# A change to a kernel

A Trainium2 kernel in raw Bass. Each change is traced through the code before it is run; then its result is given, and at the end why.

## The inputs

From the reference program:

~~~python
D_MODEL = 1024
BATCH = 1
SEQ = 512
DEPTH = 2
HEAD_DIM = 64
NSA_Q_HEADS = 6
NSA_KV_HEADS = 2
NSA_HPG = NSA_Q_HEADS // NSA_KV_HEADS
NSA_WIDTH = NSA_Q_HEADS * HEAD_DIM
N_BRANCH = 3
NSA_KV_COLS = N_BRANCH * 2 * NSA_KV_HEADS * HEAD_DIM
CMP_BLOCK = 32
CMP_STRIDE = 16
CMP_HIDDEN = 64
SEL_BLOCK = 64
SEL_TOP_N = 16
WINDOW = 512
FORCE_SCORE = 1.0e4
GLA_HEADS = 6
GLA_DK = 32
GLA_DV = 64
GLA_WIDTH = GLA_HEADS * GLA_DV
GLA_GATE_RANK = 16
GLA_GATE_NORM = 16.0
GLA_CHUNK = 64
POOL_WINDOWS = (2, 4, 8, 16)
POOL_GROUPS = 4
POOL_GROUP = 64
POOL_WIDTH = POOL_GROUPS * POOL_GROUP
MIX_WIDTH = NSA_WIDTH + GLA_WIDTH + POOL_WIDTH
SPLIT_SIZES = (NSA_WIDTH, NSA_KV_COLS, NSA_Q_HEADS * N_BRANCH,
               GLA_HEADS * GLA_DK, GLA_HEADS * GLA_DK, GLA_WIDTH, GLA_GATE_RANK, GLA_WIDTH,
               POOL_WIDTH)
P_IN = sum(SPLIT_SIZES)
D_FF = 4 * D_MODEL
ROPE_THETA = 500000.0
ROPE_DIM = HEAD_DIM // 4
Q_BLOCK = 128
SEL_Q_BLOCK = 32
LN_EPS = 1e-5
NA_QC = 16
def setup_inputs(seed=0):
    out = dict(first_inputs(seed))
    for name, value in second_inputs(seed + 1).items():
        if name != "x":
            out[name + "_2"] = value
    return out
def setup_inputs(seed=0):
    import zlib
    import numpy as np
    out = dict(_drawn_inputs(seed))
    spreads = {}
    factors = {'cmp_pos': 8.815,
     'gla_w_gate2': 2.931,
     'gla_b_gate': 8.0,
     'gla_norm_g': 22.282,
     'pool_scale': 25.904,
     'b_sink_2': 8.0}
    for name, (base, spread) in spreads.items():
        noise = np.random.default_rng([zlib.crc32(name.encode()), seed]).standard_normal(out[name].shape)
        drawn = base * np.exp(spread * noise) if base else spread * noise
        out[name] = __import__('jax').numpy.asarray(drawn.astype(out[name].dtype))
    for name, factor in factors.items():
        out[name] = (out[name] * factor).astype(out[name].dtype)
    return out
~~~

## The kernel

This version passes the check below. Parts that the changes do not touch are left out, as marked.

~~~python
from contextlib import ExitStack, contextmanager
import numpy as np
import concourse.bass as bass
from concourse import mybir
F32 = mybir.dt.float32
F32R = mybir.dt.float32r
ALU = mybir.AluOpType
ACT = mybir.ActivationFunctionType
AX = mybir.AxisListType
P = 128
S = 512
D = 1024
DC = D // P
# ... lines 14 to 62 left out
TILES4 = dict(tile=4, used0=1, used1=1, used4=1, used5=1)
# ... lines 64 to 74 left out
def together(width, lag=None):
    order = []
    for k in range(DC + (lag or 0)):
        if k < DC:
            order += [(t, k) for t in range(width)]
        if lag is not None and k >= lag:
# ... lines 81 to 91 left out
    at, due = 0, []
# ... lines 93 to 114 left out
def plan_n(order):
    dense = woven(N_PROJ, N_PART, lambda d: False, order)
    next(dense)
    at = moved = 0
    def take(n):
# ... lines 120 to 125 left out
        for _ in range(n):
# ... lines 127 to 130 left out
            yield from PLACED.get(at, ())
# ... lines 132 to 222 left out
class Count:
# ... lines 224 to 230 left out
    def at(self, name, back=0, div=1, mult=1):
        v = (self.n.get(name, 0) // div - back) * mult
        for i, per in self.loops:
            k = per.get(name, 0) // div * mult
            if k:
                v = i * k + v
        return v
    def tick(self, name, k=1):
        self.n[name] = self.n.get(name, 0) + k
# ... lines 240 to 249 left out
    def wait(self, sem, k=1):
        self.tick(sem.name, k)
        self.eng.wait_ge(sem, self.at(sem.name))
    @contextmanager
    def loop(self, rounds, **per):
        if rounds == 1:
            yield 0
            return
        start = dict(self.n)
        with self.eng.Fori(0, rounds) as i:
            self.loops.append((i, per))
            yield i
            self.loops.pop()
        did = {k: v - start.get(k, 0) for k, v in self.n.items() if v != start.get(k, 0)}
        assert did == per, f"one round adds {did}"
        for k, v in per.items():
            self.n[k] += v * (rounds - 1)
def build(nc, stream, x_t, p_t, small, vecs, tab1, tab_a, tab_b, consts, out):
    n_units = stream.shape[0]
    with ExitStack() as ctx:
        place = [16512]
        def at(name, shape, dt=F32, offset=None):
            size = int(np.prod(shape[1:])) * 4
            if offset is None:
                offset = place[0]
                place[0] += (size + 31) // 32 * 32
            return nc.alloc_sbuf_tensor_at(name, shape, dt, offset=offset)
# ... lines 277 to 289 left out
        sq = [at(f"sq{i}", [P, S]) for i in range(2)]
        tmp = [at(f"tmp{i}", [P, S]) for i in range(2)]
        prod = [at(f"prod{i}", [P, S]) for i in range(2)]
        acc = at("acc", [P, S])
# ... lines 294 to 296 left out
        ones = at("ones", [P, P])
# ... lines 298 to 361 left out
        bank = [ctx.enter_context(nc.psum_tensor(f"bank{i}", [P, S], F32)) for i in range(8)]
# ... lines 363 to 366 left out
        unit_done = sem("unit_done")
# ... lines 368 to 370 left out
        sq_done, acc_done = sem("sq_done"), sem("acc_done")
        z_added = sem("z_added")
        gate_made, pair_made = sem("gate_made"), sem("pair_made")
        stat_done, pre_done = sem("stat_done"), sem("pre_done")
# ... lines 375 to 434 left out
        def b_ropes(qc):
            return sum(n[0] != "v" for n in B_TILES[:B_TILES.index(f"q{qc}") + 1])
        def b_scores(s, g):
            return scb[s % 3][:, g, (3 - len(b_blocks(s))) * P:3 * P]
        block = ctx.enter_context(nc.Block())
        @block.sync
        def _(sp):
            c = Count(sp)
            for n in range(n_units):
                if n == 1:
                    sp.wait_ge(h_in[2], 16)
                if n in APART:
                    sp.dma_start(raw_apart[:, :], stream[n, :, :]).then_inc(apart_in, 16)
                    continue
                if n >= 4:
                    held = max(u for u in range(n) if u not in APART and in_ring(u) == in_ring(n) - 4)
                    sp.wait_ge(unit_done, held + 1)
                sp.dma_start(raw_of(n)[:, :], stream[n, :, :]).then_inc(raw_in[in_ring(n) % 4], 16)
            for k in range(DC):
                sp.wait_ge(h_ready, 7 * DC + k + 1)
                sp.dma_start(out[k], h[:, k, :]).then_inc(out_done, 16)
            sp.wait_ge(out_done, 16 * DC)
        @block.gpsimd
        def _(pool):
            c = Count(pool)
            pool.dma_start(ident[:, :], consts[0]).then_inc(consts_in, 16)
            pool.dma_start(ones[:, :], consts[1]).then_inc(consts_in, 16)
            pool.dma_start(vec[:, :], vecs).then_inc(consts_in, 16)
            pool.memset(eps[:, 0:1], LN_EPS).then_inc(pool_step, 1)
            pool.memset(eps[:, 1:2], RMS_EPS).then_inc(pool_step, 1)
            c.tick("pool_step", 2)
            def acc_read():
                k = c.n.get("stats", 0)
# ... lines 468 to 483 stand in the diff
                    b = c.next_tile()
                    if m == 0:
                        pool.wait_ge(bank_free[b], c.at(f"used{b}"))
                    if m:
                        pool.wait_ge(bank_free[b], c.at(f"used{b}"))
                        pool.tensor_tensor(acc[:, :], h[:, 0, :] if m == 1 else acc[:, :], h[:, m, :],
                                           ALU.add).then_inc(z_added, 1)
                        c.wait(z_added)
                c.next_tile()
            def link(ins):
                ins.then_inc(pool_step, 1)
                c.wait(pool_step)
            def window_sums(k):
                a, b = acc[:, :], rs_in[:, :]
                src = proj[:, PU + k, :]
                cur, nxt, w, res = src, a, 1, {}
                for _ in range(2 + 2 * k):
                    pool.tensor_copy(nxt[:, 0:w], cur[:, 0:w])
                    link(pool.tensor_tensor(nxt[:, w:S], cur[:, w:S], cur[:, 0:S - w], ALU.add))
                    w *= 2
                    res[w] = nxt
                    cur, nxt = nxt, b if nxt is a else a
                for e in range(2):
                    r = slice(e * HD, e * HD + HD)
                    ins = pool.tensor_tensor(win[r, :], res[(2, 4, 8, 16)[2 * k + e]][r, :],
                                             tb1[r, T_ICNT + k * S:T_ICNT + k * S + S], ALU.mult)
                link(ins)
                pool.tensor_tensor(src, win[:, :], src, ALU.subtract).then_inc(pooled, 1)
                c.wait(pooled)
            def first_mixers(order):
                c.start(banks_first)
                for stage, k in plan_n(order):
                    if stage == "unit" and k < N_PROJ:
                        b = c.next_tile()
                        if k in ROPED:
# ... lines 519 to 523 left out
                            pool.tensor_tensor(ap, ap, rt, ALU.add).then_inc(rope_done, 1)
# ... lines 525 to 529 left out
            def after(units_):
                pool.wait_ge(unit_done, units_)
# ... lines 532 to 547 left out
            def rope(ap, sin):
                k = c.n.get("rope", 0)
                rt = prod[k % 2][:, :]
                pool.wait_ge(bank_free[c.b], c.at(f"used{c.b}"))
                link(pool.tensor_tensor(rt, rt, sin, ALU.mult))
                pool.tensor_tensor(ap, ap, rt, ALU.add).then_inc(rotated, 1)
                c.tick("rope")
            def ropes_a():
                c.start(banks_mixer)
                for stage, k in plan_a():
                    if stage == "unit" and k < A_NEED:
                        c.next_tile()
                        if k % A_TILES < A_QK:
                            rope(aq[k // A_TILES % 2][:, k % A_TILES, :], tba[:, A_SIN:A_SIN + S])
                    elif stage == "part":
                        c.next_tile()
            def ropes_b():
                c.start(banks_mixer)
                for stage, k in plan_b():
                    if stage == "unit" and k < len(B_TILES):
                        c.next_tile()
                        if B_TILES[k][0] != "v":
                            rope(b_home(k)[:, :], tbb[:, B_SIN:B_SIN + S])
                    elif stage == "part":
                        c.next_tile()
            for layer in range(DEPTH):
                square_sums()
                u += ffn
                after(u)
                tb, tab = ((tba, tab_a), (tbb, tab_b))[layer]
                pool.dma_start(tb[:, 0:2 * S], tab[:, 0:2 * S]).then_inc(tab_in, 16)
                pool.dma_start(tb[:, 2 * S:], tab[:, 2 * S:]).then_inc(mask_in, 16)
                c.start(banks_gated)
                c.skip_tiles(2 * FF2C + DC)
                c.wait(trig_ready)
                if layer == 0:
                    ropes_a()
# ... lines 585 to 591 stand in the diff
                square_sums()
                u += ffn + ple
                c.start(banks_gated)
                c.skip_tiles(2 * FF2C + DC)
                c.start(banks_embed)
                c.skip_tiles(DC)
                square_sums()
            assert u == n_units, (u, n_units)
        @block.tensor
        def _(pe):
            c = Count(pe)
            def piece(dst, u, col, src, kc, start, stop):
                hi, lo = wh[u % 4][:, col:col + P], low_of(u)[:, col:col + P]
                pe.matmul(dst, hi, src[:, kc, 0, :], start=start, stop=False)
                pe.matmul(dst, hi, src[:, kc, 1, :], start=False, stop=False)
                return pe.matmul(dst, lo, src[:, kc, 0, :], start=False, stop=stop)
            def free_tile():
                b = c.next_tile()
                if c.n[f"used{b}"] > 1:
                    pe.wait_ge(bank_free[b], c.at(f"used{b}", back=1))
                return bank[b][:, :]
            def unit(dst, src, chunks, start, stop, ready=None):
                pe.wait_ge(split_done, c.at("unit") + 1)
                for j, kc in enumerate(chunks):
                    if ready is not None:
                        c.wait(ready)
                    mm = piece(dst, c.n.get("unit", 0), kc % 8 * P, src, kc, start and j == 0,
                               stop and j == len(chunks) - 1)
                mm.then_inc(unit_done, 1)
                c.tick("unit")
            def tile(src, spread=(range(8),), ready=None):
                dst = free_tile()
                for n, chunks in enumerate(spread):
                    unit(dst, src, chunks, n == 0, n == len(spread) - 1, ready=ready)
            def tiles_of(n, src, spread=(range(8),), ready=None):
                for k in range(4):
                    tile(src, spread, *((ready,) if k == 0 else ()))
                with c.loop(n // 4 - 1, unit=4 * len(spread), **TILES4):
                    for k in range(4):
                        tile(src, spread)
            def first_tiles(order, summed=True, before=None):
                u, dst = c.n["unit"], {}
                for t, kc in order:
                    if t == 0:
                        if kc == 7 and summed:
                            pre_sum()
                        c.wait(x_ready)
                    if kc == 0:
                        if before is not None:
                            before(t)
                        dst[t] = free_tile()
                        pe.wait_ge(split_done, u + t + 1)
                    mm = piece(dst[t], u + t, kc * P, x, kc, kc == 0, kc == 7)
                    if kc == 7:
                        mm.then_inc(unit_done, 1)
                        c.tick("unit")
            def read_all():
                pe.wait_ge(bank_free[c.b], c.at(f"used{c.b}"))
                if c.n.get("pairs", 0):
                    pe.wait_ge(ot_ready, c.n["pairs"])
            def stat(added, n, last, made=None):
                c.wait(added, n)
                pe.matmul(bank[2][:, :], ones[:, :], acc[:, :], start=True, stop=False)
                if made is None:
                    read_all()
                else:
                    c.wait(made, DC)
                pe.matmul(bank[2][:, :], ones[:, :], last, start=False, stop=True).then_inc(stat_done, 1)
            def stat_z():
# ... lines 661 to 666 stand in the diff
                    pe.matmul(bank[3][:, :], ones[:, :], sq[k % 2][:, :], start=k == 0,
                              stop=k == DC - 1).then_inc(sq_used, 1)
                c.tick("sq_used", DC)
            def pre_sum():
                c.tick("sq_made", DC)
                c.wait(sq_used, DC)
                pe.matmul(bank[3][:, :], ones[:, :], acc[:, :], start=True, stop=True).then_inc(pre_done, 1)
            def turn(groups, banks=(4, 5)):
                for g in groups:
                    k, n = c.n.get("turn", 0), len(banks)
                    if k >= n:
                        pe.wait_ge(turn_read, c.at("turn", back=n - 1))
                    for i, (dst, src) in enumerate(g):
                        mm = pe.transpose(dst(bank[banks[k % n]]), src, ident[:src.shape[0], :src.shape[0]])
                    mm.then_inc(turned, 1)
                    c.tick("turn")
            def ds():
                for n in range(8):
                    t, half = n // 2, n % 2
                    r = slice(half * 64, half * 64 + 64)
                    for hh in range(6):
                        gi, q = hh // 4, hh % 4
                        mm = pe.matmul(bank[(2, 3, 6, 7)[half * 2 + gi]][q * 32:q * 32 + 32, n // 2 * HD:n // 2 * HD + HD],
                                       gt[2][r, :, :].rearrange("p a s -> p (a s)")[:, t * 192 + hh * 32:t * 192 + hh * 32 + 32],
                                       gv_t(r, t, hh), start=True, stop=True, skip_group_check=True)
                mm.then_inc(ds_done, 1)
            def inside(t):
                ts = slice(t * P, t * P + P)
                for hh in range(6):
                    r = slice(hh % 4 * 32, hh % 4 * 32 + 32)
                    mm = pe.matmul(bank[(2, 3, 6, 7)[hh % 4]][:, hh // 4 * P:hh // 4 * P + P],
                                   gt[1][r, hh // 4, ts], proj[r, (GQ, GQX)[hh // 4], ts],
                                   start=True, stop=True, skip_group_check=True)
                mm.then_inc(am_done, 1)
# ... lines 701 to 747 left out
            def group_bank1():
                if c.n.get("group1", 0):
# ... lines 750 to 813 left out
            def dense_n(layer, n, order):
# ... lines 815 to 832 left out
                if m < N_PROJ and j == 7 or m >= N_PROJ and n % 8 == 7:
                    mm.then_inc(unit_done, 1)
# ... lines 835 to 839 left out
            def rest_n(layer):
                for m in range(DC):
                    dst = free_tile()
                    for j in range(DC - N_PART):
# ... lines 844 to 849 left out
                        if at_ % 8 == 7:
                            mm.then_inc(unit_done, 1)
# ... lines 852 to 855 left out
            for layer in range(DEPTH):
                unit0[0] = c.n.get("unit", 0)
                order = BY_TWO if layer else []
                c.start(banks_first)
                for stage, k in plan_n(order):
# ... lines 861 to 885 left out
                    elif stage == "read_norm":
# ... lines 887 to 889 left out
                        pe.matmul(bank[6][:, :], tb1[:, T_B64:T_B64 + P], sq[0][:, :], start=True, stop=True).then_inc(go_stat, 1)
# ... lines 891 to 909 left out
                for half in range(2):
                    if half == 0:
# ... lines 912 to 914 left out
                        with c.loop(3, unit=4, **TILES4):
# ... lines 916 to 922 left out
            def ffn2():
# ... lines 924 to 927 left out
                with c.loop(FF2C // 2 - 2, unit=4, **TILES4):
# ... lines 929 to 931 left out
            def dense(n, n_tiles, part, o, outs0):
# ... lines 933 to 950 left out
                if own and kc == 7 or not own and n % 8 == 7:
                    mm.then_inc(unit_done, 1)
# ... lines 953 to 955 left out
            def rest(part, n_chunks, o, outs0):
                for m in range(DC):
# ... lines 958 to 965 left out
                    if at_ % 8 == 7:
                        mm.then_inc(unit_done, 1)
# ... lines 968 to 970 left out
            def group_bank():
                if c.n.get("group", 0):
# ... lines 973 to 1046 left out
                    g, k = divmod(j, 2) if nb == 2 else (i, j)
                    mm = pe.transpose(dst[:, chunk(j)], b_scores(s, g)[:, chunk(k)], ident[:, :])
                mm.then_inc(grp_done, 1)
            def values_b(s):
                qc, t = divmod(s, QT)
                nb = len(b_blocks(s))
                pe.wait_ge(grp_read, c.n["group"])
                if t == 0:
                    pe.wait_ge(o_lo, 4 + qc)
                if s == 0:
                    evicted(4)
                for k, kt in enumerate(b_blocks(s)):
                    for g in range(2):
                        mm = pe.matmul(bank[7][rows(g), chunk(t)], bv[qc // 4][:, kt, rows(g)], ptb[:, chunk(nb * g + k)],
                                       start=k == 0, stop=k == nb - 1, skip_group_check=True)
                mm.then_inc(v_done, 1)
            def mixer_b():
                unit0[0] = c.n["unit"]
                c.start(banks_mixer)
                for stage, k in plan_b():
                    if stage == "dense":
                        dense(k, len(B_TILES), B_PART, bo, 4)
                    elif stage == "turn":
                        evicted(k)
                        turn_values(bvs)
                    elif stage == "scores":
                        scores_b(k)
                    elif stage == "blocks":
                        blocks_b(*k)
                    elif stage == "values":
                        values_b(k)
                rest(B_PART, DC, bo, 4)
            for layer in range(DEPTH):
                ffn2()
# ... lines 1081 to 1089 stand in the diff
                    pe.wait_ge(split_done, c.n["unit"] + 1)
                    for j, b in enumerate(EMB_BANKS[n]):
                        pe.wait_ge(bank_free[b], c.n[f"used{b}"])
                        if n == 1 and j >= 2:
                            pe.wait_ge(emb_read, 8 * layer + j - 1)
                        for kc in range(2):
                            mm = piece(bank[b][:, :], c.n["unit"], j * 256 + kc * P, px, kc, kc == 0, kc == 1)
                        if j < 3:
                            mm.then_inc(emb_made, 1)
                        else:
                            mm.then_inc(unit_done, 1)
                            c.tick("unit")
                        if n == j == 0:
                            stat_sq()
                c.start(banks_embed)
                first_tiles(GATED, before=lambda t: pe.wait_ge(emb_read, 8 * layer + 3 + t))
                pe.wait_ge(emb_read, 8 * layer + 7)
                for k in range(4):
                    tile(x)
                stat_sq()
        @block.scalar
        def _(act):
            c = Count(act)
            def split(k=1):
                for _ in range(k):
                    n = c.n.get("split", 0)
                    if n < n_units:
                        if n in APART:
                            c.wait(apart_in, 16)
                        else:
                            act.wait_ge(raw_in[in_ring(n) % 4], c.at("ring", back=-1, div=4, mult=16))
                            c.tick("ring")
                        act.activation(wh[n % 4][:, :], raw_of(n)[:, :], ACT.Copy).then_inc(hi_done, 1)
                        c.tick("split")
            def split_after(d, counts):
                split(counts[d] if d < len(counts) else 1)
# ... lines 1126 to 1131 left out
            def square(k):
                n = c.n.get("sqm", 0)
                if n >= 2:
                    act.wait_ge(sq_used, n - 1)
                act.activation(sq[k % 2][:, :], h[:, k, :], ACT.Square).then_inc(sq_made, 1)
                c.tick("sqm")
            def layer_norm(g, b, to_x, after=None):
                c.tick("stat_done")
# ... lines 1140 to 1144 left out
                for k in range(DC):
# ... lines 1146 to 1150 left out
                    act.activation(h[:, k, :], prod[k % 2][:, :], ACT.Identity, bias=bias).then_inc(affine, 1)
                    if after is not None:
                        after(k)
            def pre_chunk(g, k, ready):
                c.wait(ready)
                act.activation(x[:, k, 0, :], h[:, k, :], ACT.Copy, scale=vec[:, g + k:g + k + 1]).then_inc(x_hi, 1)
                square(k)
                if k == 1:
                    split()
            def unit_over():
                if c.n.get("begun", 0):
                    c.n["begun"] -= 1
                else:
                    c.wait(unit_done)
            def pre_rstd():
                c.wait(unit_done)
                split()
                c.tick("begun")
                c.tick("sq_used", DC)
                c.wait(pre_done)
                rstd(bank[3][:, :], 1, rs_in)
            def rms_pre(g, then=None):
                for k in range(DC):
                    pre_chunk(g, k, h_ready)
                    if then is not None:
                        then(k)
                pre_rstd()
            def rms_post():
                c.wait(stat_done)
                rstd(bank[2][:, :], 1)
            def tile_square(n):
                for k in range(n):
                    c.wait(unit_done)
                    if k < n - 1:
# ... lines 1185 to 1194 stand in the diff
                act.preload_act_table_set("natural_log_exp_and_others")
            for k in range(4):
                act.dma_start(h[:, 2 * k:2 * k + 2, :],
                              x_t[2 * k * P:2 * k * P + 2 * P].rearrange("(c p) t -> p c t", p=P)).then_inc(h_in[k], 16)
            log_exp()
            split()
            act.wait_ge(pool_step, 2)
            for k in range(DC):
                if k % 2 == 0:
                    act.wait_ge(h_in[k // 2], 16)
                act.activation(x[:, k, 0, :], h[:, k, :], ACT.Copy).then_inc(x_hi, 1)
            split(2)
            act.wait_ge(consts_in, 48)
            for layer in range(DEPTH):
                def gate_log(i):
                    w, bg = (128, 64)[i], V_BG + 2 * layer + i
                    c.wait(z_done)
                    link(act.activation(gt[0][0:w, i, :], bank[6 + i][0:w, :], ACT.Abs, bias=vec[0:w, bg:bg + 1]))
                    link(act.activation(gt[0][0:w, i, :], gt[0][0:w, i, :], ACT.Exp, scale=-1.0))
                    act.activation(gt[0][0:w, i, :], gt[0][0:w, i, :], ACT.Ln, bias=1.0).then_inc(gk_act, 1)
                def grow(i):
                    w = (128, 64)[i]
                    c.wait(gk_done)
                    act.activation(gt[2][0:w, i, :], gt[0][0:w, i, :], ACT.Exp, scale=1.0 / 16).then_inc(gla_exp, 1)
                    act.activation(gt[1][0:w, i, :], gt[0][0:w, i, :], ACT.Exp, scale=-1.0 / 16).then_inc(gla_exp, 1)
                def end_exp(i):
                    w = (128, 64)[i]
                    c.wait(gk_done)
                    act.activation(gt[0][0:w, i, :], gt[0][0:w, i, :], ACT.Exp, scale=1.0 / 16).then_inc(gla_exp, 1)
                def silu(k):
                    if k:
                        c.wait(go_out)
                    link(act.activation(prod[0][:, :], proj[:, GO + k, :], ACT.Exp, scale=-1.0))
                    link(act.activation(prod[0][:, :], prod[0][:, :], ACT.Ln, bias=1.0))
                    act.activation(prod[0][:, :], prod[0][:, :], ACT.Exp, scale=-1.0).then_inc(go_silu, 1)
# ... lines 1230 to 1249 left out
                for stage, k in plan_n(BY_TWO if layer else []):
                    if stage == "unit":
                        c.wait(unit_done)
                        if k < N_PROJ:
                            c.next_tile()
                        split()
# ... lines 1256 to 1268 left out
                    elif stage == "hidden" and k == 1:
                        c.wait(cmp_bias)
                        act.activation(hid[:, :, 0:N_CMP], sq[1][:, 64:128].rearrange("p (a n) -> p a n", a=2)[:, :, 0:N_CMP],
# ... lines 1272 to 1274 left out
                    elif stage == "read_sq":
                        c.wait(go_copied)
                        act.activation(sq[0][:, :], tmp[0][:, :], ACT.Square).then_inc(go_sq, 1)
# ... lines 1278 to 1303 left out
                for k in range(DC - N_PART):
                    c.wait(unit_done)
                    split()
                c.skip_tiles(DC)
                layer_norm(V_LN + 32 * layer, V_LN + 32 * layer + 8, True)
                def up4(i):
                    for k in range(4):
                        c.wait(unit_done)
                        b = c.next_tile()
                        act.activation(tmp[k % 2][:, :], bank[b][:, :], ACT.Relu).then_inc(relu_done, 1)
                        split()
                        act.wait_ge(bank_free[b], c.at(f"used{b}"))
                        act.activation(mid[:, i * 4 + k, 0, :], prod[k % 2][:, :], ACT.Copy).then_inc(mid_hi, 1)
                c.start(banks_up)
                for half in range(2):
                    up4(0)
                    with c.loop(3, split=4, ring=4, unit_done=4, **TILES4) as i:
                        up4(i + 1)
                    with c.loop(2, split=8, ring=8, unit_done=8, **TILES4):
                        for k in range(4):
                            for _ in range(2):
                                c.wait(unit_done)
                                split()
                            c.next_tile()
                layer_norm(V_LN + 32 * layer + 16, V_LN + 32 * layer + 24, layer == 0,
                           None if layer == 0 else lambda k: pre_chunk(V_RMS, k, affine))
            def ffn2(embed=False):
                def two(i, counts=()):
                    for k in range(2):
                        unit_over()
                        b = c.next_tile()
                        split_after(2 * k, counts)
                        act.wait_ge(bank_free[b], c.at(f"used{b}"))
                        act.activation(tmp[k][:, :], tmp[k][:, :], ACT.Silu).then_inc(gate_made, 1)
                        c.wait(unit_done)
                        c.next_tile()
                        split_after(2 * k + 1, counts)
                        c.wait(pair_made)
                        act.activation(mid[:, i * 2 + k, 0, :], prod[k][:, :], ACT.Copy).then_inc(mid_hi, 1)
                c.start(banks_gated)
                two(0, AFTER_NORM)
                two(1)
                with c.loop(FF2C // 2 - 2, split=4, ring=4, unit_done=4, pair_made=2, **TILES4) as i:
                    two(i + 2)
                log_exp()
                if embed:
                    c.wait(p_in, 16)
# ... lines 1351 to 1359 stand in the diff
                    ended = (m + 1) * n_units % 8 == 0
# ... lines 1361 to 1367 stand in the diff
                act.wait_ge(v_done, 4 * (n + 1))
                act.activation(dst, src, ACT.Copy).then_inc(o_hi, 1)
            def exps_a(s):
                act.wait_ge(m_ready, s + 1)
                for g in range(2):
                    sc = sca[s % 2][:, g, :]
                    act.activation(sc, sc, ACT.Exp, bias=nms[:, s % 3, g:g + 1], scale=0.125,
                                   accum_out=dns[:, s % 3, g:g + 1]).then_inc(e_done, 1)
            def mixer_a():
                c.start(banks_mixer)
                for stage, k in plan_a():
                    if stage == "unit":
                        unit_over()
                        if k < A_NEED:
                            c.next_tile()
                        split_after(k, AFTER_NORM)
                    elif stage == "part":
                        c.next_tile()
                    elif stage == "turn":
                        c.tick("group")
                        act.wait_ge(grp_done, c.n["group"])
                        act.activation(av[k // A_TILES % 2][:, :, k % A_TILES - A_QK, :],
                                       bank[6][:, :].rearrange("p (t d) -> p t d", t=QT), ACT.Copy).then_inc(grp_read, 1)
                    elif stage == "exps":
                        exps_a(k)
                    elif stage == "blocks":
                        s, i = k
                        c.tick("group")
                        if i < 2:
                            act.wait_ge(grp_done, c.n["group"])
                            if s:
                                act.wait_ge(v_done, s)
                            act.activation(pta[:, i * S:i * S + S], bank[6][:, :], ACT.Copy).then_inc(grp_read, 1)
                    elif stage == "out":
# ... lines 1402 to 1436 left out
            for layer in range(DEPTH):
# ... lines 1438 to 1450 left out
                def emb_out(n, j):
                    if j < 3:
                        act.wait_ge(emb_made, 6 * layer + 3 * n + j + 1)
                    else:
                        c.wait(unit_done)
                    act.activation(emb[:, 4 * n + j, :], bank[EMB_BANKS[n][j]][:, :], ACT.Copy).then_inc(emb_read, 1)
                    if j == 3:
                        split()
                def embeds(k):
                    for n, j in {0: [(0, 2)], 1: [(0, 3)], 2: [(1, 0), (1, 1)], 3: [(1, 2), (1, 3)]}.get(k, []):
# ... lines 1461 to 1466 left out
                for k in range(DC):
# ... lines 1468 to 1471 left out
                    act.activation(tmp[k % 2][:, :], tmp[k % 2][:, :], ACT.Sigmoid).then_inc(gate_made, 1)
# ... lines 1473 to 1475 left out
                    square_of(y[:, k, :])
# ... lines 1477 to 1480 left out
        def _(dve):
            c = Count(dve)
            def split(k=1):
                for _ in range(k):
                    n = c.n.get("hi_done", 0)
                    if n < n_units:
# ... lines 1487 to 1489 left out
            def split_after(d, counts):
                split(counts[d] if d < len(counts) else 1)
# ... lines 1492 to 1499 left out
            def layer_norm(g, to_x, after=None):
                c.wait(stat_done)
# ... lines 1502 to 1514 left out
                for k in range(DC):
# ... lines 1516 to 1521 left out
                    elif after is not None:
                        after(k)
            def low_part(g, k):
# ... lines 1525 to 1527 left out
                if k:
                    both = 2 if k == 1 else 1
                    c.wait(sq_made, both)
                    dve.tensor_tensor(acc[:, :], sq[0][:, :] if k == 1 else acc[:, :], sq[k % 2][:, :],
                                      ALU.add).then_inc(sq_used, both)
                    c.wait(sq_used, both)
                if k == 1:
                    split()
            def residual(g, pre=None, then=None):
# ... lines 1537 to 1540 left out
                def add(k):
                    c.wait(part_made)
                    dve.tensor_tensor(h[:, k, :], h[:, k, :], prod[k % 2][:, :], ALU.add).then_inc(h_ready, 1)
                part(0)
                add(0)
                part(1)
                for k in range(DC):
                    if k + 1 < DC:
                        add(k + 1)
                    if k + 2 < DC:
                        part(k + 2)
                    if pre is not None:
                        low_part(pre, k)
                    if then is not None:
                        then(k)
                if pre is not None:
                    begin()
            def unit_over():
                if c.n.get("begun", 0):
                    c.n["begun"] -= 1
                else:
                    c.wait(unit_done)
            def begin():
                c.wait(unit_done)
                split()
# ... lines 1566 to 1570 left out
            def copy_tile_sq(dst, n):
                for k in range(n):
                    c.wait(unit_done)
                    if k < n - 1:
                        split()
                c.wait(sq_done)
                free(dve.tensor_copy(dst, bank[c.peek()][:, :]))
                split()
            def turned_into(dst, src, banks=(4, 5)):
                c.wait(turned)
                k = c.n.get("turn", 0)
                dve.tensor_copy(dst, src(bank[banks[k % len(banks)]])).then_inc(turn_read, 1)
                c.tick("turn")
            def gate_sum(layer, i):
# ... lines 1585 to 1589 left out
                link(dve.tensor_scalar(tmp[i][0:w, :], bank[6 + i][0:w, :], vec[0:w, bg:bg + 1], 0.0, ALU.add, ALU.min))
                link(dve.tensor_tensor(tmp[i][0:w, :], tmp[i][0:w, :], gt[0][0:w, i, :], ALU.subtract))
                dve.tensor_tensor_scan(gt[0][0:w, i, :], tb1[0:w, T_RESET:T_RESET + S], tmp[i][0:w, :], 0.0,
                                       ALU.mult, ALU.add).then_inc(gk_done, 1)
# ... lines 1594 to 1614 left out
            def states():
                link(dve.memset(st_gla[:, 0, :, :], 0.0))
                c.wait(ds_done)
                for n in range(7):
                    for gi, w in enumerate((128, 64)):
                        ins = dve.scalar_tensor_tensor(
                            st_gla[0:w, n + 1, gi, :], st_gla[0:w, n, gi, :], prod[1][0:w, gi * 8 + n:gi * 8 + n + 1],
                            bank[(2, 3, 6, 7)[n % 2 * 2 + gi]][0:w, n // 2 * HD:n // 2 * HD + HD], ALU.mult, ALU.add)
# ... lines 1623 to 1645 left out
            def hidden(k):
                z, u, t = (sq[1][:, i * 64:i * 64 + 64].rearrange("p (a n) -> p a n", a=2) for i in range(3))
                if k == 0:
# ... lines 1649 to 1651 left out
                    for kind in range(2):
                        ins = dve.tensor_scalar(z[:, kind, 0:N_CMP], bank[5][:, kind * 32:kind * 32 + N_CMP],
                                                cmpb[:, kind:kind + 1], None, ALU.add)
                    link(ins)
                    link(dve.tensor_tensor(t[:, :, 0:N_CMP], z[:, :, 0:N_CMP], z[:, :, 0:N_CMP], ALU.mult))
                    link(dve.tensor_scalar(t[:, :, 0:N_CMP], t[:, :, 0:N_CMP], 0.044715, 1.0, ALU.mult, ALU.add))
                    dve.tensor_tensor(u[:, :, 0:N_CMP], t[:, :, 0:N_CMP], z[:, :, 0:N_CMP], ALU.mult).then_inc(cmp_bias, 1)
                if k == 2:
                    dve.memset(hid[:, :, N_CMP:32], 0.0)
                    c.wait(gate_exp)
                    link(dve.tensor_scalar(t[:, :, 0:N_CMP], hid[:, :, 0:N_CMP], 1.0, None, ALU.add))
# ... lines 1663 to 1674 left out
            def read_copy():
                c.wait(go_done)
                dve.tensor_copy(tmp[0][0:64, :], bank[2][0:64, :])
                dve.tensor_copy(tmp[0][64:128, :], bank[3][64:128, :]).then_inc(go_copied, 1)
            def read_out(layer, cc):
# ... lines 1680 to 1683 left out
                link(dve.scalar_tensor_tensor(tmp[1][:, :], tmp[0][:, :], vec[:, ng:ng + 1], rs[:, :], ALU.mult, ALU.mult))
                dve.tensor_tensor(proj[:, GO + cc, :], tmp[1][:, :], prod[0][:, :], ALU.mult).then_inc(go_out, 1)
                c.wait(go_out)
            def scores(layer, s):
# ... lines 1688 to 1693 left out
                for b in range(2):
                    for g in range(2):
                        dve.tensor_tensor_reduce(
                            out=sc1[s % 2][:, g, b, 0:n], in0=bank[2 + 2 * b + g][:, 0:n], in1=caus, scale=1.0,
                            scalar=-3.0e38, op0=ALU.add, op1=ALU.max, accum_out=mx1[:, s % 3, g, b:b + 1]).then_inc(score_read, 1)
                        c.wait(score_read)
                dve.tensor_scalar(nm1[:, s % 3, :, :], mx1[:, s % 3, :, :], -0.125, None, ALU.mult).then_inc(max_ready, 1)
                if t == 0:
                    for g in range(2):
                        dve.tensor_tensor(scc[:, g, :], bank[4 + g][:, P:2 * P], tb1[:, T_CMP:T_CMP + P],
                                          ALU.add).then_inc(score_read, 1)
# ... lines 1705 to 1710 left out
            def norm_n(layer, s):
# ... lines 1712 to 1721 left out
                if t == 0:
                    c.wait(cexp_done)
                    four = scc[:, :, :].rearrange("p g (t n) -> p g t n", n=32)
                    link(dve.tensor_reduce(out=dnc[:, :, :], in_=four, axis=AX.X, op=ALU.add))
# ... lines 1726 to 1730 left out
            def turned_chunk(ch, banks=(4,)):
# ... lines 1732 to 1737 left out
                }.get(ch, (proj[:, ch, :], lambda b: b[:, :])), banks)
            split()
# ... lines 1740 to 1742 left out
            split(2)
# ... lines 1744 to 1750 left out
            for layer in range(DEPTH):
                c.start(banks_first)
                for stage, k in plan_n(BY_TWO if layer else []):
                    if stage == "unit":
                        c.wait(unit_done)
                        if k < N_PROJ:
# ... lines 1757 to 1764 left out
                            split()
                    elif stage == "part":
# ... lines 1767 to 1769 left out
                        free(dve.scalar_tensor_tensor(h[:, k, :], h[:, k, :], ALPHA, b[:, :], ALU.mult, ALU.add))
                        if (k + 1) * N_PART // 8 > k * N_PART // 8:
                            split()
# ... lines 1773 to 1788 left out
                    elif stage == "sigmoid" and k == 1:
                        c.wait(gate_exp)
                        link(dve.tensor_scalar(gate_c[:, :, :], gate_c[:, :, :], 1.0, None, ALU.add))
# ... lines 1792 to 1813 left out
                for m in range(DC):
                    blocks_ = range(m * (DC - N_PART), (m + 1) * (DC - N_PART))
                    ended = any(at_ % 8 == 7 for at_ in blocks_)
                    if ended:
                        c.wait(unit_done)
# ... lines 1819 to 1821 left out
                    free(dve.tensor_tensor(h[:, m, :], h[:, m, :], b[:, :], ALU.add))
                    if ended:
                        split()
                layer_norm(V_LN + 32 * layer, True)
                def up4(i):
                    for k in range(4):
                        c.wait(unit_done)
                        c.wait(relu_done)
                        b = bank[c.peek()]
                        free(dve.tensor_tensor(prod[k % 2][:, :], tmp[k % 2][:, :], b[:, :], ALU.mult))
                        split()
# ... lines 1833 to 1835 left out
                for half in range(2):
                    up4(0)
                    with c.loop(3, hi_done=4, unit_done=4, relu_done=4, mid_hi=4, **{"made mid_ready": 4}, **TILES4) as i:
                        up4(i + 1)
                    with c.loop(2, hi_done=8, unit_done=8, **TILES4) as i:
                        for k in range(4):
                            c.wait(unit_done)
                            split()
                            c.wait(unit_done)
                            b = bank[c.peek()]
                            hm = h[:, i * 4 + k, :]
                            free(dve.scalar_tensor_tensor(hm, hm, ALPHA if half == 0 else 1.0, b[:, :], ALU.mult, ALU.add))
                            split()
                layer_norm(V_LN + 32 * layer + 16, layer == 0, lambda k: low_part(V_RMS, k))
            def ffn2(embed=False):
                def two(i, counts=()):
                    for k in range(2):
                        scale_tile(tmp[k][:, :])
# ... lines 1854 to 1858 left out
                        dve.tensor_tensor(prod[k][:, :], tmp[k][:, :], prod[k][:, :], ALU.mult).then_inc(pair_made, 1)
# ... lines 1860 to 1864 left out
                with c.loop(FF2C // 2 - 2, hi_done=4, unit_done=4, mid_hi=2, gate_made=2, **{"made mid_ready": 2}, **TILES4) as i:
# ... lines 1866 to 1870 left out
                with c.loop(2, hi_done=12, unit_done=12, sq_done=4, **TILES4) as i:
# ... lines 1872 to 1878 left out
            def roped(dst, src, cos, view):
                k = c.n.get("roped", 0)
# ... lines 1881 to 1889 left out
            def rest(n_units):
                for m in range(DC):
                    if (m + 1) * n_units % 8:
                        c.wait(part_done)
                    else:
                        c.wait(unit_done)
                    free(dve.tensor_tensor(y[:, m, :], bank[c.peek()][:, :], y[:, m, :], ALU.add))
                    if (m + 1) * n_units % 8 == 0:
                        split()
                c.tick("sq_done", DC)
# ... lines 1900 to 1902 left out
            def masked(dst, src, mask, mx_):
                dve.tensor_tensor_reduce(out=dst, in0=src, in1=mask, scale=1.0, scalar=-3.0e38, op0=ALU.add,
# ... lines 1905 to 1927 left out
            def mixer_a():
                trig(grouped(tba[:, A_COS:A_COS + S]), grouped(tba[:, A_SIN:A_SIN + S]), regrouped(rs_in[:, :]))
                c.start(banks_mixer)
                for stage, k in plan_a():
# ... lines 1932 to 1941 left out
                    elif stage == "part":
                        part_of(k, k == DC - 1)
                        if k in (2, 5, 7):
                            split()
# ... lines 1946 to 1979 left out
            def mixer_b():
                trig(tbb[:, B_COS:B_COS + S], tbb[:, B_SIN:B_SIN + S], rs_in[:, :])
                c.start(banks_mixer)
                for stage, k in plan_b():
# ... lines 1984 to 1992 left out
                    elif stage == "part":
                        part_of(k, k % 2)
                        if k % 2:
                            split()
# ... lines 1997 to 2008 left out
            for layer in range(DEPTH):
# ... lines 2010 to 2020 left out
                def emb_splits(k):
                    if k in (2, 4):
                        c.wait(unit_done)
                        split()
# ... lines 2025 to 2027 left out
                for k in range(DC):
                    unit_over()
                    free(dve.tensor_tensor(tmp[k % 2][:, :], bank[c.peek()][:, :], rs_in[:, :], ALU.mult))
                    split_after(2 + k, AFTER_EMBED)
                    c.wait(gate_made)
                    dve.tensor_tensor(y[:, k, :], tmp[k % 2][:, :], emb[:, k, :], ALU.mult).then_inc(sig_done, 1)
                c.tick("sq_done", DC)
                residual(g + 56, g + 64 if layer < DEPTH - 1 else None)
def tables():
# ... lines 2037 to 2040 left out
    cos, sin = np.ones((P, S), f), np.zeros((P, S), f)
# ... lines 2042 to 2182 left out
~~~

## The check

Each version is built for the chip and then run in the instruction-level simulator with its race detector on. The run must end, and the outputs must be finite and agree with the reference within bounds. A version can fail by a data race, a semaphore race, a deadlock, NaN or inf, wrong values, a read of memory that it has not written, or a refusal by the build. The simulator fills memory that was never written with NaN and refuses most reads of bytes that still belong to an earlier tile.

## Change 1, to the kernel above

~~~diff
--- before.py
+++ after.py
@@ -468,16 +468,17 @@
                 if k:
                     pool.wait_ge(stat_done, k)
                 c.tick("stats")
-            def square_sums():
+            def square_sums(direct=1):
                 acc_read()
                 c.wait(pre_done)
                 pool.memset(acc[:, :], 0.0).then_inc(acc_done, 1)
                 c.wait(acc_done)
-                for m in range(DC - 1):
+                for m in range(DC - direct):
                     c.wait(sq_done)
-                    pool.tensor_tensor(acc[:, :], acc[:, :], sq[m % 2][:, :], ALU.add).then_inc(acc_done, 1)
-                    c.wait(acc_done)
-                c.tick("sq_done")
+                    k = direct if m == DC - direct - 1 else 1
+                    pool.tensor_tensor(acc[:, :], acc[:, :], sq[m % 2][:, :], ALU.add).then_inc(acc_done, k)
+                    c.wait(acc_done, k)
+                c.tick("sq_done", direct)
             def z_sums():
                 acc_read()
                 for m in range(DC - 1):
@@ -585,7 +586,7 @@
                 else:
                     ropes_b()
                 c.skip_tiles(DC)
-                square_sums()
+                square_sums((3, 1)[layer])
                 u += (40, 20)[layer]
                 pool.wait_ge(sq_used, DC * (2 * DEPTH + 4 * layer + 3))
                 pool.dma_start(pf[:, :, :], p_t[layer].rearrange("(c p) t -> p c t", p=P)).then_inc(p_in, 16)
@@ -661,6 +662,14 @@
                 stat(z_added, DC - 2, h[:, DC - 1, :])
             def stat_sq():
                 stat(acc_done, DC, sq[1][:, :], sq_done)
+            def stat_few():
+                c.wait(acc_done, DC)
+                pe.matmul(bank[2][:, :], ones[:, :], acc[:, :], start=True, stop=False)
+                c.wait(sq_done, DC - 3)
+                for src in (tmp[0], tmp[1], sq[1]):
+                    c.wait(sq_done)
+                    mm = pe.matmul(bank[2][:, :], ones[:, :], src[:, :], start=False, stop=src is sq[1])
+                mm.then_inc(stat_done, 1)
             def stat_chunks():
                 for k in range(DC):
                     c.wait(sq_made)
@@ -1081,9 +1090,10 @@
                 stat_sq()
                 if layer == 0:
                     mixer_a()
+                    stat_few()
                 else:
                     mixer_b()
-                stat_sq()
+                    stat_sq()
                 ffn2()
                 c.wait(p_ready, 2)
                 for n in range(2):
@@ -1185,10 +1195,13 @@
                         split()
                 square_of(bank[c.next_tile()][:, :])
                 split()
-            def square_of(src):
+            def square_of(src, dst=None):
                 k = c.n.get("sqs", 0)
-                act.wait_ge(acc_done, c.at("acc") + 1)
-                act.activation(sq[k % 2][:, :], src, ACT.Square).then_inc(sq_done, 1)
+                if dst is None:
+                    if k:
+                        act.wait_ge(acc_done, c.at("acc"))
+                    dst = sq[k % 2]
+                act.activation(dst[:, :], src, ACT.Square).then_inc(sq_done, 1)
                 c.tick("sqs")
                 c.tick("acc")
             def log_exp():
@@ -1351,9 +1364,8 @@
                     for k in range(2):
                         act.activation(px[:, k, 0, :], pf[:, k, :], ACT.Copy).then_inc(p_hi, 1)
                     c.wait(p_ready, 2)
-                with c.loop(2, split=12, ring=12, unit_done=12, sqs=4, acc=4, **TILES4):
-                    for k in range(4):
-                        tile_square(3)
+                for k in range(DC):
+                    tile_square(3)
             def rest(n_units):
                 for m in range(DC):
                     b = c.next_tile()
@@ -1361,7 +1373,7 @@
                     if ended:
                         c.wait(unit_done)
                     act.wait_ge(bank_free[b], c.at(f"used{b}"))
-                    square_of(y[:, m, :])
+                    square_of(y[:, m, :], {5: tmp[0], 6: tmp[1], 7: sq[1]}.get(m) if n_units == 1 else None)
                     if ended:
                         split()
             def out_hi(dst, src, n):
~~~

### Trace

1. The diff, hunk by hunk.
 - Pool `square_sums(direct=1)`: the number of adds becomes `DC - direct`, the last add increments `acc_done` by `direct`, and the `sq_done` tick becomes `direct`.
 - Pool mixer call: `square_sums((3, 1)[layer])`.
 - PE `stat_few`: ones-matmuls of `acc`, `tmp[0]`, `tmp[1]`, `sq[1]` into bank 2, then `stat_done`.
 - PE layer loop: `stat_few()` after `mixer_a`, `stat_sq()` after `mixer_b`.
 - ACT `square_of(src, dst=None)`: the `acc_done` threshold drops by one, is skipped at k=0, and is skipped whenever `dst` is given.
 - ACT `ffn2`: the loop of 2 x 4 becomes 8 unrolled `tile_square(3)`.
 - ACT `rest`: when `n_units == 1`, m=5, 6, 7 go to `tmp[0]`, `tmp[1]`, `sq[1]`.

2. Do the `acc_done` totals hold? With direct=1 the memset gives 1 and the adds m=0..6 give 1 each, so 8. With direct=3 the memset gives 1, the adds m=0..3 give 4, and the add m=4 has `k = direct` = 3, so 8. `c.wait(acc_done, k)` ticks the same numbers. ACT ticks "acc" once per square, 8 per stage. PE waits `c.wait(acc_done, DC)`. All three engines stay at multiples of 8, so the thresholds agree.

3. `sq_done`: ACT increments 8 per stage. Pool waits 5 and ticks 3 in the direct stage. PE in `stat_few` waits 5, then 1 three times, reaching 8. DVE does `c.tick("sq_done", DC)` in `rest`. The order of increments is ACT's m order, so the 6th, 7th and 8th belong to `tmp[0]`, `tmp[1]`, `sq[1]`, which matches the tuple in `stat_few`. The sum is squares 0..4 in `acc` plus three direct ones: all eight chunks once.

4. Is the relaxed threshold safe on the default path? Call the stage base B, a multiple of 8. Square j waits `acc_done >= B + j`, which is the memset plus adds 0..j-2 finished. It overwrites `sq[j%2]`, last holding square j-2, and add j-2 is covered. For j=0 the wait is `>= B`, the previous stage's last add. For j=1 the wait is B+1, this stage's memset; Pool ran `acc_read()` first, which waits `stat_done`, so PE has finished reading `sq[1]` of the previous stage. The ordinary path closes.

5. j=0 formerly waited for the memset, hence for `pre_done`. Is `sq[0]` still being read by `low_part`? The printed `pre_rstd` has ACT itself execute `c.wait(pre_done)`. PE's pre matmul follows `c.wait(sq_used, DC)`, so DVE's reads are over. That orders the `rms_pre` stages. For the first stage, the call following `layer_norm` is in left-out lines; those lines are not judged.

6. Unrolled `tile_square`: 8 calls, each with 3 units, give 24 splits, equal to 2 x 12. `sqs` advances by 8 and tile use by 8. Parity `k % 2` is now taken directly. DVE keeps `c.loop(2, hi_done=12, unit_done=12, sq_done=4, ...)`, the same totals. No count shifts.

7. Is `n_units == 1` reached in layer 0? The call of ACT's `rest` is left out. DVE splits in A's parts at `k in (2, 5, 7)`, which are exactly the k where `(k+1)*3//8` rises, so A's part covers three units. `out_hi` waits and `o_lo, 4 + qc` put B's outputs after four of A's, so A has four chunks and one remaining unit. In B, splits at odd k give four units of eight chunks, leaving 4. The new Pool argument 3 and `stat_few` for layer 0 fit the same reading: the map is active in `mixer_a` only.

8. Hand run of ACT `rest` in layer 0, base B, and `sqs` a multiple of 8.
 - m=0: `sq[0]`, waits B.
 - m=1: `sq[1]`, waits B+1.
 - m=2: `sq[0]`, waits B+2 (add 0 done).
 - m=3: `sq[1]`, waits B+3 (add 1 done).
 - m=4: `sq[0]`, waits B+4 (adds 0, 1, 2 done).
 - m=5: `tmp[0]`, no `acc_done` wait.
 - m=6: `tmp[1]`, no `acc_done` wait.
 - m=7: `sq[1]`, no `acc_done` wait.

9. What orders the m=7 write of `sq[1]` after Pool's read of square 3 in `sq[1]`? Pool's add m=3 completes at `acc_done` = B+5. The highest value ACT has waited for is B+4, at m=4. The `dst is None` test encloses the only `act.wait_ge(acc_done, ...)`, so m=7 passes through without one.

10. Could another wait cover it transitively? At m=7 ACT runs `c.wait(unit_done)` and `act.wait_ge(bank_free[b], ...)`. `unit_done` comes from a PE matmul. The visible PE gate in front of it is `free_tile`, on `bank_free`; its next `acc_done` wait stands in `stat_few`, after `mixer_a`. `bank_free` for these tiles comes from DVE's `free(dve.tensor_tensor(y[:, m, :], ...))`, and DVE there waits `part_done` or `unit_done`, neither a Pool signal. The split's `raw_in` comes from SP, gated by `unit_done`. Pool's sine additions were earlier work and say nothing about add 3. The lines inside PE's `rest` and ACT's output stage are partly left out, but the printed ones give no edge from Pool's adds 3 or 4 to ACT m=7.

11. Can the two overlap in fact? Pool's adds are serial, each with a completion wait, and the Trainium skill's "GPSIMD Engine Reference" puts a two-input fp32 op at about 2.6 cycles per element, over 1 us for 512 columns. ACT's squares take about 186 + 427 ns by the ScalarE page, and A's rest has one chunk per tile on PE. Pool can lag by several squares. Even on a schedule where it does not lag, no semaphore orders the pair. If the write lands first, add 3 also takes chunk 7's squares.

12. Remaining: `tmp[0]` and `tmp[1]` at m=5, 6. ACT waits on DVE's freeing of the same m's bank, after earlier DVE use of `tmp`. The later reader is PE, and `stat_done` follows all three matmuls; `rms_post` waits `stat_done`. m=7 does not touch a stale PE read of `sq[1]`, since B+1 was already waited.

13. `stat_few` legality: fp32 [P, S] SBUF operands of the same form as `sq`, bank 2 output of 512 fp32, `start=True` on the first and `stop` on `sq[1]`. The `acc` matmul opens the bank as `stat` did. Pool's next memset of `acc` waits `stat_done` through `acc_read`. This holds.

14. Weighing: the counts balance, so no hang is expected. The fault met first is the unordered pair on `sq[1]` in layer 0's A mixer: Pool add m=3 reads, ACT square m=7 writes. The detector should report it before any value comparison. The residual doubt is an ordering edge in the left-out lines. The forecast is a data race.

Verdict before the run: it fails with a data race (chance of passing: 17 in 100).

### Result

The version failed with a data race.

~~~text
RaceCondition: Single-core race (core 0)
WRITE(sq1_67) without proper synchronization with prior op READ(sq1_67) which is Pool instruction #163, but this WRITE is only synchronized with Pool instructions through #162.
Prior Instruction I-1571 :  PL TensorTensor wait:S[sq_done]>=12 out=[dt.float32@acc_72_set:[[512, 128], [1, 512]]] in=[dt.float32@acc_72_set:[[512, 128], [1, 512]], dt.float32@sq1_67_set:[[512, 128], [1, 512]]] op=AluOpType.add  update:S[acc_done]++1
Current Instruction I-17051 : ACT Activation wait:S[bank_free0]>=98 out=[dt.float32@sq1_67_set:[[512, 128], [1, 512]]] in=[dt.float32@y_51_set+3584:[[4096, 128], [1, 512]], 0, 1, 0] func=ActivationFunctionType.Square  update:S[sq_done]++1
~~~

## Trying a fix

Step 9 found it. With B = 8, the Pool read in I-1571, waiting `sq_done` >= 12, is add m=3; its increment makes `acc_done` 13. ACT's I-17051 is square m=7, covered only through add m=2, #162. `square_of` must restore that wait.

~~~diff
--- before.py
+++ after.py
@@ -1202,4 +1202,6 @@
                         act.wait_ge(acc_done, c.at("acc"))
                     dst = sq[k % 2]
+                elif dst is sq[1]:
+                    act.wait_ge(acc_done, c.at("acc", back=2))
                 act.activation(dst[:, :], src, ACT.Square).then_inc(sq_done, 1)
                 c.tick("sqs")
~~~

At m=7 the count is B + 7, so `back=2` waits for B + 5, the completion of add m=3. That add needs only four squares, so no cycle arises, and no count changes. The squares at m=5 and m=6 stay free of a wait, since Pool never reads `tmp`. The remaining risk is a second race on `tmp[0]` or `tmp[1]` through a left-out line, which the first report could have hidden. A pass is more likely. Chance of passing: 84 in 100.

The patched version passed the check.

The run confirms that the wait for 13 orders the m=7 write after add m=3; the patched version was not run on a chip. It cures the fault with exactly the completion needed, and keeps the three direct squares and the relaxed threshold. It gives up only the overlap of that write with add m=3. "Pool never reads `tmp`" rests partly on left-out Pool lines; the printed ones agree, and the run reported no race there.

## Why change 1 failed

The rule is in the Trainium skill's big-picture page: engines order only through semaphores, and unsynced access to the same memory is a real hazard. Before the change every square waited for `c.at("acc") + 1`, which is 16 at m=7 and so covered every earlier add that read the slot. On a chip, a lagging Pool could add some or all of chunk 7's squares in place of chunk 3's (not run).

The trace in hindsight. Step 9 decided it, and steps 2, 3 and 6 hold on recounting. Step 7 inferred `n_units == 1` from DVE's split points, as ACT's call is left out; the message bears it out. On the default path square 15 would also write `sq[1]`, but only after waiting for `acc_done` of 15, which covers add 3; the reported write lacked that cover. Step 10 rested partly on left-out lines, and the result settles that they held no edge from Pool's add 3 to that write. Step 5 left a first-stage question on unseen lines; the passing run reported no race there. The patched version keeps the `tmp` targets without a new wait, so step 12's conclusion about them held in the simulator.

To carry over. When a change lets some writes of a rotating buffer bypass its reuse wait because they go elsewhere, check each bypassing write whose target is still one of the rotating slots. Compare the last semaphore value waited for with the value at which that slot's previous reader completes; where it falls short, the pair races unless another chain of waits or an explicit drain orders it.
